# A change to a kernel

A Trainium2 kernel in Tile. Each change is traced through the code before it is run; then its result is given, and at the end why.

## The inputs

From the reference program:

~~~python
D_MODEL = 1024
BATCH = 1
SEQ = 256
DEPTH = 2
CONV_DIM = 512
CONV_WIDTH = 3
NSA_HEADS = 8
NSA_GROUPS = 2
HEADS_PER_GROUP = NSA_HEADS // NSA_GROUPS
HEAD_DIM = 64
ROT_DIM = HEAD_DIM // 4
ROPE_THETA = 500000.0
CMP_BLOCK = 32
CMP_STRIDE = 16
CMP_HIDDEN = 256
SLC_BLOCK = 64
N_SELECT = 16
WINDOW = 512
MEM_LEN = 256
MEM_HEADS = 4
MEM_HEAD_DIM = 128
D_FF = 2816
Q_BLOCK = 128
EPS = 1e-6
NEG = -1e30
BIG = 1e30
SPLIT_SIZES = (CONV_DIM, CONV_DIM, CONV_DIM, NSA_HEADS * HEAD_DIM, 6 * NSA_GROUPS * HEAD_DIM, 3 * NSA_HEADS, MEM_HEADS * MEM_HEAD_DIM, 3 * D_MODEL)
MIX_IN = 3 * CONV_DIM + NSA_HEADS * HEAD_DIM + 6 * NSA_GROUPS * HEAD_DIM + 3 * NSA_HEADS + MEM_HEADS * MEM_HEAD_DIM + 3 * D_MODEL
kernel_name = 'hybrid_conv_nsa_memory_macaron_block'
~~~

The reference program's inputs, by name, type and shape:

~~~text
x: float32 [1, 256, 1024]
mem: float32 [1, 256, 1024]
positions: int32 [1, 256]
ffn1_norm_pre: float32 [2, 1024]
ffn1_norm_post: float32 [2, 1024]
ffn1_w_in: float32 [2, 1024, 5632]
ffn1_w_out: float32 [2, 2816, 1024]
mix_norm_pre: float32 [2, 1024]
mix_norm_post: float32 [2, 1024]
mem_norm: float32 [2, 1024]
w_mix_in: float32 [2, 1024, 6424]
conv_w: float32 [2, 3, 512]
cmp_pos_k: float32 [2, 32, 64]
cmp_pos_v: float32 [2, 32, 64]
cmp_k_w1: float32 [2, 2048, 256]
cmp_k_b1: float32 [2, 256]
cmp_k_w2: float32 [2, 256, 64]
cmp_v_w1: float32 [2, 2048, 256]
cmp_v_b1: float32 [2, 256]
cmp_v_w2: float32 [2, 256, 64]
w_mem_kv: float32 [2, 1024, 1024]
w_branch_conv: float32 [2, 512, 1024]
w_branch_nsa: float32 [2, 512, 1024]
w_branch_mem: float32 [2, 512, 1024]
w_mix_out: float32 [2, 1024, 1024]
ffn2_norm_pre: float32 [2, 1024]
ffn2_norm_post: float32 [2, 1024]
ffn2_w_in: float32 [2, 1024, 5632]
ffn2_w_out: float32 [2, 2816, 1024]
~~~

## The kernel

This version passes the check below. Parts that the changes do not touch are left out, as marked.

~~~python
import math
from contextlib import ExitStack
import concourse.bass as bass
import concourse.tile as tile
from concourse import mybir
from concourse._compat import with_exitstack
from concourse.masks import make_identity
import concourse._compat as _compat
def _warn_once_fixed(msg, *args, **kwargs):
    kwargs.pop("level", None)
    pass
_compat.warn_once_per_call_stack = _warn_once_fixed
_compat.log.warn_once_per_call_stack = _warn_once_fixed
try:
    import concourse.bass as _b
    _b.log.warn_once_per_call_stack = _warn_once_fixed
except Exception:
    pass
F32 = mybir.dt.float32
F32R = mybir.dt.float32r
I32 = mybir.dt.int32
AF = mybir.ActivationFunctionType
OP = mybir.AluOpType
AX = mybir.AxisListType
P = 128
D = 1024
DEPTH = 2
DFF = 2816
EPS = 1e-6
NEG = -1e30
LEAD = 3
AHEAD = 4
LOADS = 7
WBUFS = 8
MBUFS = 7
ORDER = 0, 2, 1
ATT_0 = 6
STEPS = 1
START = 2
TAIL = 3
WARM = 7, 2, 2
FIRST = 2
FRONT = True
GAINS = 2
RAWBUFS = 4
GBUFS = 19
TBUFS = 8
ABUFS = 6
LANES = 4
NORM_B, NORM_C = 1, 1
AWAY, BACK, SPLIT = 1, 4, 12
DBUFS = 8
CMP = 4
ATT_A, ATT_B, ATT_C, ATT_D, ATT_T = 1, 3, 2, 5, 10
CHAINS = 3, 5
STAGED = 8
PACE, PACED = 9, ("nsa", "memory")
PRE = ("ffn1_norm_pre", "mix_norm_pre", "ffn2_norm_pre", "mem_norm")
INV_FREQ = [float.fromhex(v) for v in (
    "0x1.0p+0", "0x1.8d275ep-3", "0x1.341190p-5", "0x1.ddee9cp-8",
    "0x1.72ba44p-10", "0x1.1f91f0p-12", "0x1.be2188p-15", "0x1.5a0f4ep-17")]
def _pieces(value, bits, count):
    out = []
    for _ in range(count):
        e = math.floor(math.log2(abs(value)))
        q = 2.0 ** (e - bits + 1)
        piece = math.floor(value / q) * q
        out.append(piece)
        value -= piece
        if value == 0.0:
            break
    return out
class Nothing:
    def __getattr__(self, name):
        return self
    def __call__(self, *args, **kwargs):
        return self
    def __getitem__(self, key):
        return self
    def __iter__(self):
        return iter((1, 1))
def view(ap, off, dims):
    if isinstance(ap, Nothing):
        return ap
    return bass.AP(tensor=ap.tensor, offset=ap.offset + off, ap=[list(ap.ap[0])] + [list(d) for d in dims])
def f32(ap):
    return ap.bitcast(F32)
def trunk_kernel(tc: tile.TileContext, a, out: bass.AP):
    with ExitStack() as ctx:
        def pool(name, bufs, **kw):
            return ctx.enter_context(tc.tile_pool(name=name, bufs=bufs, **kw))
# ... lines 92 to 101 left out
def program(nc, pools, a, out, plan):
# ... lines 103 to 105 left out
    class Small:
        @staticmethod
        def tile(shape, dt, name, bufs=None):
            n = 1
            for d in shape[1:]:
                n *= d
            if bufs is not None:
                return sp_pool.tile(shape, dt, name=name, bufs=bufs)
            if n <= 8:
                return sp_pool.tile(shape, dt, name=name, tag="n", bufs=24)
            return sp_pool.tile(shape, dt, name=name, tag="m", bufs=MBUFS)
    sp = Small
    def bank(name):
        return psa.tile([P, 512], F32, name=name, tag="a")
    def tbank():
        return pst.tile([P, 512], F32, name="pt", tag="t")
    def gtile(name, dt=F32):
        return gp.tile([P, 1024], dt, name=name, tag="g")
    def ttile(name, dt=F32):
        return tp.tile([P, 520], dt, name=name, tag="tmp")
    x = [consts.tile([P, D], F32, name=f"x{t}") for t in range(2)]
    idle = ttile("idle", F32R)
    nc.vector.memset(f32(idle[:, :512]), 0.0)
    def keep_clock(count):
        ps = bank("idle")
        for _ in range(count):
            nc.tensor.matmul(ps, lhsT=idle[:, :P], rhs=idle[:, :512], start=True, stop=True)
    if WARM[0]:
        keep_clock(WARM[0])
    first = consts.tile([16, P], F32, name="first")
    nc.scalar.dma_start(first, a[PRE[0]].rearrange("l (k p) -> (l k) p", p=P))
    for half in range(2):
        sl = slice(half * 512, (half + 1) * 512)
        nc.sync.dma_start(x[0][:, sl], a["x"][0, 0:P, sl])
    ident = consts.tile([P, P], F32, name="ident")
    if not dry:
        make_identity(nc, ident)
    ident_r = consts.tile([P, P], F32R, name="ident_r")
    nc.vector.tensor_copy(ident_r, ident)
    mhalf = consts.tile([P, 1], F32, name="mhalf")
    nc.gpsimd.memset(mhalf, -0.5)
    gT = consts.tile([P, 64], F32, name="gT")
    gt_ps = tbank()
    nc.tensor.transpose(gt_ps[:, :16], first, ident[0:16, 0:16])
    nc.vector.tensor_copy(gT[:, 0:16], gt_ps[:, :16])
    def other_gains():
        rest = ttile("rest")
        for i in range(3):
            nc.gpsimd.dma_start(rest[i * 16:(i + 1) * 16, 0:P], a[PRE[i + 1]].rearrange("l (k p) -> (l k) p", p=P))
        def turn():
            pt = tbank()
            nc.tensor.transpose(pt[:, :48], rest[0:48, 0:P], ident[0:48, 0:48])
            nc.vector.tensor_copy(gT[:, 16:64], pt[:, :48])
        later(STAGED, turn)
    now = [0]
    order, found, ready = [], {}, {}
    free = {"raw": RAWBUFS, "w": WBUFS, "g": GAINS}
    loads, splits = [], []
    deferred = []
    serial = [0]
    def ask(kind, key, parts=None):
        if dry:
            if key not in found:
                found[key] = [now[0], kind, key, parts, 0]
                order.append(found[key])
            found[key][4] += 1
            return nc if kind == "g" else [nc, nc]
        if key not in ready:
            fetch(key)
        return ready[key]
    def unit(key, parts):
        hi, lo = ask("w", key, parts)
        later(0, lambda: drop("w", key))
        return hi, lo
    def drop(kind, key):
        if not dry:
            left[key] -= 1
            if left[key] == 0:
                free[kind] += 1
    def gain(name, l, t):
        return ask("g", (name, l, t))
    def load(item):
        _, kind, key, parts, _ = item
        if kind == "g":
            free["g"] -= 1
            g = gbp.tile([P, D], F32, name="gB")
            nc.sync.dma_start(g, a[key[0]][key[1]].partition_broadcast(P))
            ready[key] = g
            return
        free["raw"] -= 1
        raw = rawp.tile([P, 1024], F32, name="raw")
        segments = []
        for off, step, name, l, k0, nk, c0, n, gains in parts:
            dims = [[step, nk], [1, n]] if nk > 1 else [[1, n]]
            if name == "w_branch_nsa":
                for g in range(2):
                    src = a[name][l, g * 256 + k0 * 64:g * 256 + (k0 + nk) * 64, c0:c0 + n]
                    if nk > 1:
                        src = src.rearrange("(i d) n -> d i n", d=64)
                    nc.sync.dma_start(view(raw[g * 64:(g + 1) * 64], off, dims), src)
            elif step < 0:
                dims = [[n, 2], [1, n]]
                src = a[name][l, k0 * P:(k0 + 1) * P, :].rearrange("p (h c) -> p h c", h=2)[:, :, c0:c0 + n]
                nc.sync.dma_start(view(raw, off, dims), src)
                segments.append([off + n, n, None if gains is None else gain_col(gains, l, k0)])
            else:
                src = a[name][l, k0 * P:(k0 + nk) * P, c0:c0 + n]
                if nk > 1:
                    src = src.rearrange("(k p) n -> p k n", p=P)
                nc.sync.dma_start(view(raw, off, dims), src)
            for i in range(nk):
                segments.append([off + i * step, n, None if gains is None else gain_col(gains, l, k0 + i)])
        segments.sort(key=lambda v: v[0])
        merged = []
        for seg in segments:
            if merged and merged[-1][2] == seg[2] and merged[-1][0] + merged[-1][1] == seg[0]:
                merged[-1][1] += seg[1]
            else:
                merged.append(seg)
        splits.append((item, raw, merged))
    def split_unit():
        item, raw, segments = splits.pop(0)
        free["w"] -= 1
        hi = wp.tile([P, 1024], F32R, name="whi")
        lo = wp.tile([P, 1024], F32R, name="wlo")
        for off, n, col in segments:
            h, w, v = hi[:, off:off + n], lo[:, off:off + n], raw[:, off:off + n]
            if col is None:
                nc.scalar.copy(h, v)
                nc.vector.tensor_sub(w, v, f32(h))
            else:
                g = gT[:, col:col + 1]
                nc.scalar.activation(h, v, AF.Copy, scale=g)
                nc.vector.scalar_tensor_tensor(w, v, g, f32(h), op0=OP.mult, op1=OP.subtract)
        ready[item[2]] = [hi, lo]
        free["raw"] += 1
    def gain_col(name, l, k):
        return PRE.index(name) * 16 + l * 8 + k
    def prefetch():
        if dry:
            return
        while splits and splits[0][0][0] <= now[0] + AHEAD and free["w"] > 0:
            split_unit()
        if now[0] == 0 and not prologue:
            prologue.append(True)
            for _ in range(FIRST):
                load(loads.pop(0))
            nc.sync.dma_start(x[1], a["x"][0, P:2 * P, :])
        room = {"raw": True, "g": True}
        for item in list(loads):
            if item[0] > now[0] + LOADS or not any(room.values()):
                break
            kind = "g" if item[1] == "g" else "raw"
            room[kind] = room[kind] and free[kind] > 0
            if room[kind]:
                load(item)
                loads.remove(item)
    def fetch(key):
        while key not in ready:
            if splits and (splits[0][0][2] == key or free["raw"] == 0):
                split_unit()
            else:
                item = loads.pop(0)
                if item[1] == "g" and item[2] != key:
                    raise RuntimeError(f"no room for {key} before {item[2]}")
                load(item)
                if item[1] != "g":
                    continue
    def advance():
        now[0] += 1
        for item in sorted([d for d in deferred if d[0] <= now[0]], key=lambda d: d[:2]):
            deferred.remove(item)
            item[2]()
        prefetch()
    def later(delay, fn):
        serial[0] += 1
        deferred.append((now[0] + delay, serial[0], fn))
    prologue = []
    left = {}
    if not dry:
        loads.extend(plan)
        left.update({item[2]: item[4] for item in plan})
    def mm3(ps, xh, xl, wh, wl, start, stop, skip=False):
        nc.tensor.matmul(ps, lhsT=xh, rhs=wh, start=start, stop=False, skip_group_check=skip)
        nc.tensor.matmul(ps, lhsT=xh, rhs=wl, start=False, stop=False, skip_group_check=skip)
        nc.tensor.matmul(ps, lhsT=xl, rhs=wh, start=False, stop=stop, skip_group_check=skip)
    def product(hT, name, l, cols, gains):
        ps = [bank("acc") for _ in cols]
        for k in range(8):
            parts = [(0, -1, name, l, k, 1, cols[0][0], cols[0][1], gains)]
            hi, lo = unit((name, l, cols[0][0], k), parts)
            off = 0
            for (_, n), p in zip(cols, ps):
                mm3(p[:, :n], hT[0][:, k], hT[1][:, k], hi[:, off:off + n], lo[:, off:off + n], k == 0, k == 7)
                off += n
            yield 0
        return ps
    def product2(ps, x2, hi, lo, n, k0, first, last):
        for kk in range(2):
            k = k0 + kk
            mm3(ps[:, :n], x2[0][:, k], x2[1][:, k], hi[:, kk * n:(kk + 1) * n], lo[:, kk * n:(kk + 1) * n],
                first and kk == 0, last and kk == 1)
    def halves(hT, name, l, parts, gains):
        ps = bank("acc")
        width = sum(n for _, n in parts)
        for u in range(4):
            hi, lo = unit((name, l, parts[0][0], u), [(i * n, width, name, l, 2 * u, 2, c, n, gains)
                                                      for i, (c, n) in enumerate(parts)])
            product2(ps, hT, hi, lo, width, 2 * u, u == 0, u == 3)
            yield 0
        return ps
    def evac_split(hi, lo, ps, scale=None):
        if scale is None:
            nc.scalar.copy(hi, ps)
            nc.vector.tensor_sub(lo, ps, f32(hi))
        else:
            nc.scalar.activation(hi, ps, AF.Copy, scale=scale)
            nc.vector.scalar_tensor_tensor(lo, ps, scale, f32(hi), op0=OP.mult, op1=OP.subtract)
    def transpose4(src, c0, n=4):
        pt = tbank()
        for j in range(n):
            nc.tensor.transpose(pt[:, j * P:(j + 1) * P], src[:, c0 + j * P:c0 + (j + 1) * P], ident)
        return pt
    def turn(src, n, finish, wait):
        c, f = n // P, n // 4
        make = gtile if n > 512 else ttile
        blocks = make("blocks")
        nc.vector.transpose(blocks[:, :n], view(src, 0, [[32, 4], [P, c], [1, 32]]))
        there = dram.tile([P, 1024], F32, name="there", tag="d")
        def away():
            for q in range(4):
                nc.gpsimd.dma_start(there[:, q * f:(q + 1) * f].rearrange("(p j) f -> j p f", j=32),
                                    blocks[q * 32:(q + 1) * 32, :n].rearrange("j (p f) -> j p f", p=4))
        moved = []
        def back():
            moved.append(make("moved"))
            nc.gpsimd.dma_start(moved[0][:, :n], there[:, :n])
        later(AWAY, away)
        later(BACK, back)
        later(wait, lambda: finish(view(moved[0], 0, [[32, c], [f, 4], [1, 32]])))
    def quarters(ap, c):
        return ap if dry else ap.rearrange("p (c q i) -> p c q i", c=c, q=4)
    def turn_beside(src, n, put, wait=SPLIT):
        def split(mv):
            hi, lo = gtile("turnhi", F32R), gtile("turnlo", F32R)
            hv, lv = quarters(hi[:, :n], n // P), quarters(lo[:, :n], n // P)
            nc.scalar.copy(hv, mv)
            nc.vector.tensor_sub(lv, mv, f32(hv))
            put(hi, lo)
        turn(src, n, split, wait)
    def rstd(halves):
        ss = sp.tile([P, 2], F32, name="ss2")
        for i in range(2):
            junk = ttile("junk")
            nc.scalar.activation(junk[:, :512], halves[i], AF.Square, accum_out=ss[:, i:i + 1])
        v = sp.tile([P, 1], F32, name="nv")
        nc.vector.scalar_tensor_tensor(v, ss[:, 0:1], D * EPS, ss[:, 1:2], op0=OP.add, op1=OP.add)
        r = sp.tile([P, 1], F32, name="nr")
        nc.gpsimd.tensor_tensor(r, v, mhalf, op=OP.pow)
        return r
    def transpose_split(h, scale, hi, lo, half):
        pt = transpose4(h, half * 512)
        evac_split(hi[:, half * 512:(half + 1) * 512], lo[:, half * 512:(half + 1) * 512], pt, scale)
    def tokens_last(hi, lo):
        r = "p (k t) -> p k t"
        return hi.rearrange(r, k=8), lo.rearrange(r, k=8)
    def prenorm(src, warm=False):
        hi, lo = gtile("hThi", F32R), gtile("hTlo", F32R)
        for half in range(2):
            transpose_split(src, None, hi, lo, half)
            if warm and WARM[1 + half]:
                keep_clock(WARM[1 + half])
        r = rstd([src[:, 0:512], src[:, 512:1024]])
        rs = sp.tile([P, 4], F32, name="rs", bufs=6)
        nc.gpsimd.tensor_scalar(rs[:, 0:1], r, 32.0, None, op0=OP.mult)
        nc.gpsimd.tensor_scalar(rs[:, 1:2], r, 16.0, None, op0=OP.mult)
        nc.gpsimd.tensor_tensor(rs[:, 2:3], rs[:, 0:1], rs[:, 1:2], op=OP.mult)
        nc.gpsimd.tensor_scalar(rs[:, 3:4], r, 4.0, None, op0=OP.mult)
        yield NORM_B
        return tokens_last(hi, lo), [rs[:, i:i + 1] for i in range(4)]
    def postnorm(y, t, key, factor, last=False):
        g = gain(*key)
        r = rstd(y)
        tmp = [ttile(f"pn{i}") for i in range(2)]
        for i in range(2):
            sl = slice(i * 512, (i + 1) * 512)
# ... lines 392 to 400 left out
    def output(y, name, l, count, lhs, between=None):
        steps = [[(k, 0), (k, 1)] for k in range(count)]
        if TAIL:
            steps[-TAIL:] = [[(k, 0)] for k in range(count - TAIL, count)]
            steps[-1] += [(k, 1) for k in range(count - TAIL, count)]
        for n, step in enumerate(steps):
            if between is not None:
                between(n)
            for k, i in step:
                hi, lo = unit((name, l, k), [(0, 0, name, l, k, 1, 0, 1024, None)])
                sl = slice(i * 512, (i + 1) * 512)
                xh, xl = lhs(k)
                mm3(y[i], xh, xl, hi[:, sl], lo[:, sl], k == 0, k == count - 1)
            yield 0
    def ffn(t, l, which):
        w_in, w_out = f"ffn{which}_w_in", f"ffn{which}_w_out"
        hT, (_, r_half, r2_half, _) = yield from prenorm(x[t], t == 0 and l == 0 and which == 1)
        gT, wide = [None] * 3, [None]
        def gate(j, n, pa, pb):
            th = ttile("th")
            nc.scalar.activation(th[:, :n], pa[:, :n], AF.Tanh, scale=r_half)
            nc.vector.scalar_tensor_tensor(th[:, :n], th[:, :n], 1.0, pa[:, :n], op0=OP.add, op1=OP.mult)
            if j % 2 == 0:
                wide[0] = gtile("wide")
            both, c0 = wide[0], j % 2 * 512
            nc.vector.scalar_tensor_tensor(both[:, c0:c0 + n], th[:, :n], r2_half, pb[:, :n], op0=OP.mult, op1=OP.mult)
            if j % 2 == 1:
                turn_beside(both, c0 + n, lambda hi, lo: gT.__setitem__(j // 2, (hi, lo)))
        pre = f"ffn{which}_norm_pre"
        for j in range(5):
            pa, pb = yield from product(hT, w_in, l, [(j * 512, 512), (DFF + j * 512, 512)], pre)
            gate(j, 512, pa, pb)
        ps = yield from halves(hT, w_in, l, [(2560, 256), (DFF + 2560, 256)], pre)
        gate(5, 256, ps[:, 0:256], ps[:, 256:512])
        y = [bank("y0"), bank("y1")]
        def between(k):
            if k == 4 and t == 0 and which == 1:
                begin_layer(l)
        def lhs(k):
            c = (k % 8) * P
            return [v[:, c:c + P] for v in gT[k // 8]]
        yield from output(y, w_out, l, 22, lhs, between)
        yield from postnorm(y, t, (f"ffn{which}_norm_post", l, t), 0.5, which == 2 and l == DEPTH - 1)
    dmask = consts.tile([P, P], F32, name="dmask")
    cmadd = consts.tile([P, 2, 16], F32, name="cmadd")
    cm01 = consts.tile([P, 2, 16], F32, name="cm01")
    bmask = consts.tile([P, 8], F32, name="bmask")
    gmask = consts.tile([P, 2], F32, name="gmask")
    cosT = consts.tile([P, 2, 8], F32, name="cosT")
    sinT = consts.tile([P, 2, 8], F32, name="sinT")
    smallT = consts.tile([P, 96], F32, name="smallT")
    vz = [consts.tile([P, 1024], F32R, name=f"vz{t}") for t in range(2)]
    def setup():
        other_gains()
        nc.gpsimd.memset(dmask, 0.0)
        nc.gpsimd.affine_select(dmask, dmask, pattern=[[-1, P]], compare_op=OP.is_ge, fill=NEG,
                                base=0, channel_multiplier=1)
        nc.gpsimd.memset(cmadd, 0.0)
        nc.gpsimd.memset(cm01, 1.0)
        for t in range(2):
# ... lines 461 to 469 left out
        nc.vector.tensor_reduce(gmask, view(bmask, 0, [[1, 2], [2, 4]]), axis=AX.X, op=OP.add)
        for t in range(2):
            nc.gpsimd.memset(f32(vz[t]), 0.0)
        posi = consts.tile([P, 2], I32, name="posi")
        nc.gpsimd.dma_start(posi, a["positions"].rearrange("o (t p) -> p (o t)", p=P))
        posf = consts.tile([P, 2], F32, name="posf")
        nc.vector.tensor_copy(posf, posi)
        freq = consts.tile([P, 8], F32, name="freq")
        for j, v in enumerate(INV_FREQ):
            nc.gpsimd.memset(freq[:, j:j + 1], v)
        ang = consts.tile([P, 16], F32, name="ang")
        for t in range(2):
            nc.vector.tensor_scalar(ang[:, t * 8:(t + 1) * 8], freq, posf[:, t:t + 1], None, op0=OP.mult)
        kk = consts.tile([P, 16], F32, name="kk")
        kh = consts.tile([P, 16], F32, name="kh")
# ... lines 485 to 494 left out
        lim = 3.1415925
        nc.vector.tensor_scalar(ang, ang, lim, -lim, op0=OP.min, op1=OP.max)
        nc.scalar.activation(sinT.rearrange("p t j -> p (t j)"), ang, AF.Sin)
        nc.scalar.activation(kk, ang, AF.Sin, scale=0.5)
        nc.vector.tensor_mul(kk, kk, kk)
        nc.vector.tensor_scalar(cosT.rearrange("p t j -> p (t j)"), kk, -2.0, 1.0, op0=OP.mult, op1=OP.add)
        stage = ttile("stage")
        for l in range(DEPTH):
            b = l * 48
# ... lines 504 to 508 left out
        def turn():
            pt = tbank()
            nc.tensor.transpose(pt[:, :96], stage[0:96, 0:P], ident[0:96, 0:96])
            nc.vector.tensor_copy(smallT, pt[:, :96])
        later(STAGED, turn)
    shared = {}
    def begin_layer(l):
        if l == 0:
            setup()
        S = shared[l] = {"ymem": None, "ynsa": [None] * 2, "o": [None] * 2, "parts": [0, 0],
                         "om": [None] * 2, "mparts": 0, "KC": None,
                         "kd": [None] * 2, "gt": [None] * 2, "QT": [None] * 2, "qm": [None] * 2}
        add(("mem", l), memory(l))
    def memory(l):
        S = shared[l]
        H = []
        for mt in range(2):
            m = gtile("m")
            nc.sync.dma_start(m, a["mem"][0, mt * P:(mt + 1) * P, :])
            yield 3
            H.append((yield from prenorm(m)))
        yield 6
        ps = [bank("acc") for _ in range(2)]
        def products(c0):
            for u in range(4):
                hi, lo = unit(("w_mem_kv", l, c0, u), [(0, 512, "w_mem_kv", l, 2 * u, 2, c0, 512, "mem_norm")])
                for mt in range(2):
                    product2(ps[mt], H[mt][0], hi, lo, 512, 2 * u, u == 0, u == 3)
                yield 1
        yield from products(0)
        ks = [ttile("ks") for _ in range(2)]
        for mt in range(2):
            nc.scalar.activation(ks[mt][:, :512], ps[mt], AF.Copy, scale=H[mt][1][0])
        yield 2
        ps = [bank("acc") for _ in range(2)]
# ... lines 544 to 546 left out
        for mt in range(2):
            pt = transpose4(ks[mt], 0)
            v = pt.rearrange("p (h m) -> p h m", h=4)
            evac_split(S["km"][0][:, :, mt * P:(mt + 1) * P], S["km"][1][:, :, mt * P:(mt + 1) * P], v)
        yield from products(512)
        S["vm"] = []
        for mt in range(2):
            vm = gtile("vm", F32R)
            evac_split(vm[:, 0:512], vm[:, 512:1024], ps[mt], H[mt][1][0])
            S["vm"].append(vm)
    def rope(src, n, t, write):
        A = sp.tile([P, n, 2, 8], F32, name=f"ra{n}")
        B = sp.tile([P, n, 2, 8], F32, name=f"rb{n}")
        c = view(cosT, t * 8, [[0, n], [0, 2], [1, 8]])
        s = view(sinT, t * 8, [[0, n], [0, 2], [1, 8]])
        nc.gpsimd.tensor_tensor(A, src, c, op=OP.mult)
        nc.gpsimd.tensor_tensor(B, src, s, op=OP.mult)
        write(A, B)
    def kv_first(t, l, ps, r):
        S = shared[l]
        if t == 0:
            S["G"] = [ttile(f"G{i}") for i in range(2)]
            S["KT"] = (gtile("KTh", F32R), gtile("KTl", F32R))
        kvs = ttile("kvs")
        v = kvs[:, 0:384].rearrange("p (x c) -> p x c", x=2)
        src = ps[:, 0:256].rearrange("p (x c) -> p x c", x=2)
        nc.scalar.activation(v[:, :, 0:128], src, AF.Copy, scale=r[0])
        nc.vector.tensor_scalar(v[:, :, 128:192], src[:, :, 0:64], r[0], None, op0=OP.mult)
        kd = ttile("kd")
        S["kd"][t] = kd
        dup_in(kd, 0, ps, 256, r)
        vpad(t, 0, ps, 384, r)
        def turn():
            pt = tbank()
            for i in range(2):
                nc.tensor.transpose(pt[:, i * 256:i * 256 + P], kvs[:, i * 192:i * 192 + 128], ident)
                nc.tensor.transpose(pt[:, i * 256 + P:i * 256 + 2 * P], kvs[:, i * 192 + 64:i * 192 + 192], ident)
            for i in range(2):
                G = S["G"][i]
                for half in range(2):
                    col = t * P + 1 - half
                    pr = slice(64 * half, 64 * half + 64)
                    for g in range(2):
                        which = g if half == 0 else 1 - g
                        eng = nc.scalar.copy
                        eng(G[pr, g * 260 + col:g * 260 + col + P],
                            pt[pr, i * 256 + which * P:i * 256 + (which + 1) * P])
        later(2, turn)
    def dup_in(kd, var, ps, c0, r):
        nc.scalar.activation(view(kd, var * 256, [[128, 2], [64, 2], [1, 64]]),
                             view(ps, c0, [[64, 2], [0, 2], [1, 64]]), AF.Copy, scale=r[0])
    def vpad(t, var, ps, c0, r):
        hi = view(vz[t], var * 512, [[192, 2], [1, 64]])
        lo = view(vz[t], var * 512 + 256, [[192, 2], [1, 64]])
        src = view(ps, c0, [[64, 2], [1, 64]])
        evac_split(hi, lo, src, r[0])
    def kv_second(t, l, ps, r):
        S = shared[l]
# ... lines 605 to 607 left out
        gt = sp.tile([P, 24], F32, name="gt", bufs=2)
# ... lines 609 to 611 left out
        def write(A, B):
            for half in range(2):
                dst = view(kd, half * 8, [[128, 4], [64, 2], [1, 8]])
                ia = view(A, half * 8, [[16, 4], [0, 2], [1, 8]])
                ib = view(B, (1 - half) * 8, [[16, 4], [0, 2], [1, 8]])
                nc.gpsimd.tensor_tensor(dst, ia, ib, op=OP.add if half else OP.subtract)
        rope(view(kd, 0, [[128, 4], [8, 2], [1, 8]]), 4, t, write)
        def turn():
            pt = transpose4(kd, 0).rearrange("p (v k) -> p v k", v=4)
            kth = S["KT"][0].rearrange("p (v k) -> p v k", v=4)
            ktl = S["KT"][1].rearrange("p (v k) -> p v k", v=4)
            evac_split(kth[:, :, t * P:(t + 1) * P], ktl[:, :, t * P:(t + 1) * P], pt)
        later(3, turn)
    def q_part(t, l, ps, r):
        S = shared[l]
# ... lines 627 to 629 left out
        qr = sp.tile([P, 8, 16], F32, name="qr")
        def write(A, B):
            nc.gpsimd.tensor_tensor(qr[:, :, 0:8], A[:, :, 0, :], B[:, :, 1, :], op=OP.subtract)
            nc.gpsimd.tensor_tensor(qr[:, :, 8:16], A[:, :, 1, :], B[:, :, 0, :], op=OP.add)
        rope(view(qs, 0, [[64, 8], [8, 2], [1, 8]]), 8, t, write)
        qe = gtile("qe", F32R)
        QT = [gtile("QT0", F32R), gtile("QT1", F32R)]
# ... lines 637 to 641 left out
            def go():
                for half in range(2):
                    pt = tbank()
                    for j in range(4):
                        c = half * 4 + j
                        nc.tensor.transpose(pt[:, j * P:(j + 1) * P].bitcast(F32R), qe[:, c * P:(c + 1) * P], ident_r)
                    dst = QT[i][:, half * 512:(half + 1) * 512]
                    nc.scalar.copy(dst, pt)
                if i == 0:
                    nc.scalar.copy(e[:, :, 0, 0:16], qr)
                    nc.vector.tensor_sub(e[:, :, 1, 0:16], qr, f32(e[:, :, 0, 0:16]))
# ... lines 653 to 655 left out
    def recip_gate(sums, n, gate):
        r = sp.tile([P, n], F32, name=f"rg{n}")
        nc.vector.tensor_scalar(r, sums, 1e-30, None, op0=OP.max)
        nc.vector.reciprocal(r, r)
        if gate is not None:
            nc.vector.tensor_mul(r, r, gate)
        return r
    def values(t, var, g):
        c = var * 512 + g * 128
        return vz[t][:, c:c + 128], vz[t][:, c + 256:c + 384]
    def softmax_part(s3, dg, sums, place):
        n = s3.shape[1] if not dry else 1
        nc.vector.tensor_tensor(dg, dg, view(dmask, 0, [[0, n], [1, P]]), op=OP.add)
        nm = sp.tile([P, n], F32, name=f"nm{n}")
        nc.vector.tensor_reduce(nm, s3, axis=AX.X, op=OP.max, negate=True)
        for i in range(n):
            dst, k = place(i)
            nc.scalar.activation(dst, s3[:, i], AF.Exp, bias=nm[:, i:i + 1], accum_out=sums[:, k:k + 1])
    def attend_values(t, l, parts):
        def put(hi, lo):
            def go():
                for n, (half, kt, var, g) in enumerate(parts):
                    ph, pl = [v[:, half * 512:(half + 1) * 512] for v in (hi, lo)]
                    c = var * 512 + g * 128
                    vh, vl = vz[kt][:, c:c + 128], vz[kt][:, c + 256:c + 384]
                    accumulate(t, l, 1 / len(parts), [(vh, ph), (vh, pl), (vl, ph)])
            later(ATT_D, go)
        return put
    def nsa_first(l, g):
        S = shared[l]
        QT = S["QT"][0][1]
        sums = sp.tile([P, 8], F32, name="sums")
# ... lines 688 to 697 left out
            def place(c):
                k = c % 2 * 4 + u * 2 + c // 2
                return p[:, k * P:(k + 1) * P], k
# ... lines 701 to 709 left out
    def nsa_second(l, var, g):
        S = shared[l]
        QT = S["QT"][1][1]
        KT = [k.rearrange("p (v k) -> p v k", v=4) for k in S["KT"]]
        sums = sp.tile([P, 4], F32, name="sums")
# ... lines 715 to 732 left out
    def accumulate(t, l, share, products):
        S = shared[l]
        first = S["o"][t] is None
        if first:
            S["o"][t] = bank("o")
        o = S["o"][t]
        S["parts"][t] += share
        closing = S["parts"][t] == CHAINS[t]
        for n, (st, mv) in enumerate(products):
            nc.tensor.matmul(o, lhsT=st, rhs=mv, start=(first and (n == 0)),
                             stop=(closing and n == len(products) - 1), skip_group_check=True)
        if closing:
            y = gtile("ynsa", F32R)
            evac_split(y[:, 0:512], y[:, 512:1024], o)
            S["ynsa"][t] = y
    def compress(l, i):
        S = shared[l]
        nm = "kv"[i]
        w2s = sp.tile([P, 2, 64], F32, name="w2s")
        nc.gpsimd.dma_start(w2s, a[f"cmp_{nm}_w2"][l].rearrange("(k p) d -> p k d", p=P))
        G = S["G"][i]
        base = l * 48
        F = ttile("F")
# ... lines 756 to 761 left out
        FHL = gtile("FHL", F32R)
        Fr = FHL.rearrange("p (m v n) -> p m v n", m=16, v=2)
        nc.scalar.copy(Fr[:, :, 0], Fv)
        nc.vector.tensor_sub(Fr[:, :, 1], Fv, f32(Fr[:, :, 0]))
        yield 2
        z = bank("z")
        w1 = f"cmp_{nm}_w1"
        for u in range(4):
            hi, lo = unit((w1, l, u), [(0, 256, w1, l, 4 * u, 4, 0, 256, None)])
            for mm in range(4):
                m = 4 * u + mm
                c = mm * 256
                nc.tensor.matmul(z[0:64, 0:256], lhsT=FHL[:, m * 64:(m + 1) * 64], rhs=hi[:, c:c + 256],
                                 start=(m == 0), stop=False, skip_group_check=True)
                nc.tensor.matmul(z[0:32, 0:256], lhsT=FHL[:, m * 64:m * 64 + 32], rhs=lo[:, c:c + 256],
                                 start=False, stop=(m == 15), skip_group_check=True)
            yield 1
        zc = ttile("zc")
        nc.scalar.copy(zc[0:64, 0:256], z[0:64, 0:256])
        yield 1
        zt = tbank()
# ... lines 783 to 785 left out
        zs = sp.tile([P, 2, 32], F32, name="zs")
# ... lines 787 to 790 left out
        u1 = sp.tile([P, 2, 32], F32, name="u1")
        nc.vector.tensor_mul(u1, zs, zs)
        nc.vector.tensor_scalar(u1, u1, 0.044715, 1.0, op0=OP.mult, op1=OP.add)
        nc.vector.tensor_mul(u1, u1, zs)
        nc.scalar.activation(u1, u1, AF.Tanh, scale=math.sqrt(2.0 / math.pi))
        nc.vector.tensor_scalar(u1, u1, 0.5, 0.5, op0=OP.mult, op1=OP.add)
        nc.vector.tensor_mul(u1, u1, zs)
        if i == 0:
            w2r = ttile("w2r", F32R)
            wh = w2r[:, 0:256].rearrange("p (k v d) -> p k v d", k=2, v=2)
            wl = w2r[:, 256:512].rearrange("p (k v d) -> p k v d", k=2, v=2)
            src = view(w2s, 0, [[64, 2], [0, 2], [1, 64]])
            nc.scalar.copy(wh, src)
            nc.vector.tensor_sub(wl, src, f32(wh))
            gh = sp.tile([P, 2, 32], F32R, name="gh")
            gl = sp.tile([P, 2, 32], F32R, name="gl")
# ... lines 807 to 813 left out
            kc = sp.tile([P, 2, 32], F32R, name="kc", bufs=1)
            evac_split(kc[:, :, 0:16], kc[:, :, 16:32], ps[:, 0:32].rearrange("p (g n) -> p g n", g=2))
            S["KC"] = kc
        else:
            wh = sp.tile([P, 2, 64], F32R, name="w2vh")
            wl = sp.tile([P, 2, 64], F32R, name="w2vl")
# ... lines 820 to 832 left out
            vs = sp.tile([P, 64], F32, name="vs")
            nc.scalar.copy(vs[0:96], ps[0:96, 0:64])
            vf = sp.tile([P, 64], F32R, name="vf")
            nc.scalar.copy(vf[0:96], vs[0:96])
            vlo = sp.tile([P, 64], F32, name="vlo")
            nc.vector.tensor_sub(vlo[64:96], vs[64:96], f32(vf[64:96]))
            vst = sp.tile([P, 128], F32R, name="vst", bufs=1)
# ... lines 840 to 846 left out
    def cmp_attention(t, l):
        S = shared[l]
        QT = S["QT"][t][0]
# ... lines 850 to 855 left out
        sc = sp.tile([P, 8, 16], F32, name="sc")
        nc.vector.tensor_tensor(sc, s4[:, :, 1], view(cmadd, t * 16, [[0, 8], [1, 16]]), op=OP.add)
        nc.vector.tensor_tensor(sc, sc, s4[:, :, 0], op=OP.add)
        nm = sp.tile([P, 8], F32, name="nmc")
        nc.vector.tensor_reduce(nm, sc, axis=AX.X, op=OP.max, negate=True)
        nc.vector.tensor_tensor(sc, sc, view(nm, 0, [[1, 8], [0, 16]]), op=OP.add)
        nc.scalar.activation(sc, sc, AF.Exp)
        nc.vector.tensor_tensor(sc, sc, view(cm01, t * 16, [[0, 8], [1, 16]]), op=OP.mult)
        sm = sp.tile([P, 8], F32, name="smc")
# ... lines 865 to 871 left out
        pt = tbank()
# ... lines 873 to 879 left out
    def mem_query(t, l, ps, r):
        S = shared[l]
        qs = ttile("qms")
        nc.scalar.activation(qs[:, :512], ps, AF.Copy, scale=r[0])
        def turn():
            pt = transpose4(qs, 0)
            qT = gtile("qmT", F32R)
            evac_split(qT[:, 0:512], qT[:, 512:1024], pt)
            S["qm"][t] = qT
            if t == 1:
                S["ymT"] = [gtile("ymemh", F32R), gtile("ymeml", F32R)]
                for u in range(2):
                    add(("memory", l), mem_attention(l, u), True)
        later(2, turn)
    def mem_attention(l, u):
        S = shared[l]
        kmh, kml = S["km"]
        scale = 128.0 ** -0.5
        p = gtile("pm")
        sums = sp.tile([P, 4], F32, name="sumsm")
        for t in range(2):
# ... lines 901 to 908 left out
            nm = sp.tile([P, 2], F32, name="nmm")
# ... lines 910 to 916 left out
        r = sp.tile([P, 4], F32, name="rm")
# ... lines 918 to 943 left out
    def conv_part(t, l, u_s, c_ps, r):
        S = shared[l]
# ... lines 946 to 948 left out
        def turn():
            pt = transpose4(v, 0)
            vT = tp.tile([P, 4, 130], F32, name="vT", tag="tmp")
            if t == 0:
                nc.gpsimd.memset(vT[:, :, 0:2], 0.0)
                S["carry"] = sp.tile([P, 4, 2], F32, name="carry", bufs=1)
            else:
                nc.gpsimd.tensor_copy(vT[:, :, 0:2], S["carry"])
            nc.scalar.copy(vT[:, :, 2:130], pt.rearrange("p (c s) -> p c s", c=4))
            if t == 0:
                nc.gpsimd.tensor_copy(S["carry"], vT[:, :, 128:130])
            base = l * 48 + 32
            for c in range(4):
# ... lines 962 to 965 left out
                nc.vector.scalar_tensor_tensor(dst, vT[:, c, 0:128], w[0], dst, op0=OP.mult, op1=OP.add)
        later(2, turn)
        return cT
    def conv_out(cT, b_ps, r, put):
        bs = ttile("bs")
        nc.scalar.activation(bs[:, :512], b_ps, AF.Copy, scale=r[0])
        def turn():
            pt = transpose4(bs, 0)
            nc.vector.tensor_tensor(cT[:, :512], cT[:, :512], pt, op=OP.mult)
            y = gtile("yconv", F32R)
            nc.scalar.copy(y[:, 0:512], cT[:, :512])
            nc.vector.tensor_sub(y[:, 512:1024], cT[:, :512], f32(y[:, 0:512]))
            put(y)
        later(2, turn)
    def branch(yT, name, l, n0):
        ps = bank("br")
        for u in range(2):
            hi, lo = unit((name, l, n0, u), [(0, 512, name, l, 2 * u, 2, n0, 512, None)])
            product2(ps, yT, hi, lo, 512, 2 * u, u == 0, u == 1)
            yield 0
        return ps
    pending, lanes, counts, paced = [], [], {}, [0]
    def add(key, task, front=False):
        counts[key] = counts.get(key, 0) + 1
        if front and FRONT:
            n = sum(1 for k, _ in pending if k[0] == key[0])
            pending.insert(n, (key, task))
        else:
            pending.append((key, task))
    def background():
        while pending and len(lanes) < LANES and (pending[0][0][0] not in PACED or now[0] >= paced[0]):
            key, task = pending.pop(0)
            if key[0] in PACED:
                paced[0] = now[0] + PACE
            lanes.append([now[0], key, task])
        for lane in lanes:
            if lane[0] <= now[0]:
# ... lines 1003 to 1007 left out
                return True
        return False
    def done(key):
        return counts.get(key, 0) == 0
    def mixer(t, l):
        S = shared[l]
        hT, r = yield from prenorm(x[t])
        pre = "mix_norm_pre"
        def columns(c0, n=512):
            return halves(hT, "w_mix_in", l, [(c0, n)], pre)
        ps = yield from columns(2048)
        kv_first(t, l, ps, r)
        ps = yield from columns(2560, 280)
        kv_second(t, l, ps, r)
        def squeeze():
            for i in range(2):
                add(("cmp", l), compress(l, i))
        if t == 1:
            later(1, squeeze)
        ps = yield from columns(1536)
        q_part(t, l, ps, r)
        def attend():
            for g in range(2):
                if t == 0:
                    add(("nsa", l, t), nsa_first(l, g))
                else:
                    for var in range(2):
                        add(("nsa", l, t), nsa_second(l, var, g))
        later(ATT_0, attend)
        ps = yield from columns(2840)
        mem_query(t, l, ps, r)
        ps = yield from columns(0)
        u_s = ttile("us")
        nc.scalar.activation(u_s[:, :512], ps, AF.Copy, scale=r[0])
        ps = yield from columns(1024)
        cT = conv_part(t, l, u_s, ps, r)
        ps = yield from columns(512)
        made = []
        conv_out(cT, ps, r, made.append)
        merged = gtile("merged")
        for b in ORDER:
            name = ("w_branch_conv", "w_branch_nsa", "w_branch_mem")[b]
            for n in range(2):
                pg = yield from columns(3352 + b * 1024 + n * 512)
                th = ttile("gth")
                nc.scalar.activation(th[:, :512], pg, AF.Tanh, scale=r[1])
                if b == 2:
                    yield ("until", lambda: S["ymem"] is not None)
                    yT = [v.rearrange("p (k s) -> p k s", k=4)[:, :, t * P:(t + 1) * P] for v in S["ymT"]]
                else:
                    if b == 1:
                        yield ("until", lambda: S["ynsa"][t] is not None)
                    both = (made[0] if b == 0 else S["ynsa"][t]).rearrange("p (v k s) -> p v k s", v=2, k=4)
                    yT = (both[:, 0], both[:, 1])
                pb = yield from branch(yT, name, l, n * 512)
                dst = merged[:, n * 512:(n + 1) * 512]
                if b == ORDER[0]:
                    nc.vector.scalar_tensor_tensor(dst, th[:, :512], 1.0, pb, op0=OP.add, op1=OP.mult)
                else:
                    nc.vector.scalar_tensor_tensor(th[:, :512], th[:, :512], 1.0, pb, op0=OP.add, op1=OP.mult)
                    nc.vector.tensor_add(dst, dst, th[:, :512])
        yield NORM_C
        mh, ml = gtile("mThi", F32R), gtile("mTlo", F32R)
        for half in range(2):
            transpose_split(merged, 0.5, mh, ml, half)
        mT = tokens_last(mh, ml)
        yield NORM_B
        y = [bank("y0"), bank("y1")]
        yield from output(y, "w_mix_out", l, 8, lambda k: (mT[0][:, k], mT[1][:, k]))
        yield from postnorm(y, t, ("mix_norm_post", l, t), 1.0)
    def stream(t):
        for l in range(DEPTH):
            yield from ffn(t, l, 1)
            yield from mixer(t, l)
            yield from ffn(t, l, 2)
    streams = [stream(0), stream(1)]
    resume, blocked, steps, live = [0, START], [None, None], [0, 0], [True, True]
    prefetch()
    while any(live):
        for t in range(2):
            if blocked[t] is not None and blocked[t]():
                blocked[t] = None
        able = [t for t in range(2) if live[t] and blocked[t] is None and resume[t] <= now[0]]
        if not able or (able == [0] and live[1] and steps[0] - steps[1] >= LEAD):
            background()
            advance()
            continue
        if len(able) == 2:
            t = 0 if steps[0] - steps[1] < LEAD else 1
        else:
            t = able[0]
        try:
            got = next(streams[t])
        except StopIteration:
            live[t] = False
            continue
        if isinstance(got, tuple):
            blocked[t] = got[1]
        elif got:
            resume[t] = now[0] + got
        else:
            steps[t] += 1
            for _ in range(STEPS):
# ... lines 1111 to 1113 left out
_INS = ['x', 'mem', 'positions', 'ffn1_norm_pre', 'ffn1_norm_post', 'ffn1_w_in', 'ffn1_w_out',
        'mix_norm_pre', 'mix_norm_post', 'mem_norm', 'w_mix_in', 'conv_w',
        'cmp_pos_k', 'cmp_pos_v', 'cmp_k_w1', 'cmp_k_b1', 'cmp_k_w2', 'cmp_v_w1', 'cmp_v_b1', 'cmp_v_w2',
        'w_mem_kv', 'w_branch_conv', 'w_branch_nsa', 'w_branch_mem', 'w_mix_out',
        'ffn2_norm_pre', 'ffn2_norm_post', 'ffn2_w_in', 'ffn2_w_out']
def kernel(**inputs):
# ... lines 1120 to 1126 left out
    for name in _INS:
        v = _np.ascontiguousarray(inputs[name])
        arrays[f"in_{name}_dram"] = v
        args[name] = nc.dram_tensor(f"in_{name}_dram", v.shape, _mybir.dt.from_np(v.dtype),
                                    kind="ExternalInput").ap()
    o = nc.dram_tensor("out_0_dram", (1, 256, 1024), F32, kind="ExternalOutput").ap()
# ... lines 1133 to 1137 left out
~~~

## The check

Each version is built for the chip and then run in the instruction-level simulator with its race detector on. The run must end, and the outputs must be finite and agree with the reference within bounds. A version can fail by a data race, a semaphore race, a deadlock, NaN or inf, wrong values, a read of memory that it has not written, or a refusal by the build. The simulator fills memory that was never written with NaN and refuses most reads of bytes that still belong to an earlier tile. Tile gives a tile its slot at its first write; tiles of one tag take their slots in the order in which the code first writes them, while other ready work may be reordered; a deadlock over slots is found when the kernel is built.

## Change 1, to the kernel above

~~~diff
--- before.py
+++ after.py
@@ -194,8 +194,8 @@
             return
         free["raw"] -= 1
         raw = rawp.tile([P, 1024], F32, name="raw")
-        segments = []
-        for off, step, name, l, k0, nk, c0, n, gains in parts:
+        width = 0
+        for off, step, name, l, k0, nk, c0, n in parts:
             dims = [[step, nk], [1, n]] if nk > 1 else [[1, n]]
             if name == "w_branch_nsa":
                 for g in range(2):
@@ -207,40 +207,23 @@
                 dims = [[n, 2], [1, n]]
                 src = a[name][l, k0 * P:(k0 + 1) * P, :].rearrange("p (h c) -> p h c", h=2)[:, :, c0:c0 + n]
                 nc.sync.dma_start(view(raw, off, dims), src)
-                segments.append([off + n, n, None if gains is None else gain_col(gains, l, k0)])
+                width = max(width, off + 2 * n)
             else:
                 src = a[name][l, k0 * P:(k0 + nk) * P, c0:c0 + n]
                 if nk > 1:
                     src = src.rearrange("(k p) n -> p k n", p=P)
                 nc.sync.dma_start(view(raw, off, dims), src)
-            for i in range(nk):
-                segments.append([off + i * step, n, None if gains is None else gain_col(gains, l, k0 + i)])
-        segments.sort(key=lambda v: v[0])
-        merged = []
-        for seg in segments:
-            if merged and merged[-1][2] == seg[2] and merged[-1][0] + merged[-1][1] == seg[0]:
-                merged[-1][1] += seg[1]
-            else:
-                merged.append(seg)
-        splits.append((item, raw, merged))
+            width = max(width, off + (nk - 1) * step + n)
+        splits.append((item, raw, width))
     def split_unit():
-        item, raw, segments = splits.pop(0)
+        item, raw, n = splits.pop(0)
         free["w"] -= 1
         hi = wp.tile([P, 1024], F32R, name="whi")
         lo = wp.tile([P, 1024], F32R, name="wlo")
-        for off, n, col in segments:
-            h, w, v = hi[:, off:off + n], lo[:, off:off + n], raw[:, off:off + n]
-            if col is None:
-                nc.scalar.copy(h, v)
-                nc.vector.tensor_sub(w, v, f32(h))
-            else:
-                g = gT[:, col:col + 1]
-                nc.scalar.activation(h, v, AF.Copy, scale=g)
-                nc.vector.scalar_tensor_tensor(w, v, g, f32(h), op0=OP.mult, op1=OP.subtract)
+        nc.scalar.copy(hi[:, :n], raw[:, :n])
+        nc.vector.tensor_sub(lo[:, :n], raw[:, :n], f32(hi[:, :n]))
         ready[item[2]] = [hi, lo]
         free["raw"] += 1
-    def gain_col(name, l, k):
-        return PRE.index(name) * 16 + l * 8 + k
     def prefetch():
         if dry:
             return
@@ -289,10 +272,10 @@
         nc.tensor.matmul(ps, lhsT=xh, rhs=wh, start=start, stop=False, skip_group_check=skip)
         nc.tensor.matmul(ps, lhsT=xh, rhs=wl, start=False, stop=False, skip_group_check=skip)
         nc.tensor.matmul(ps, lhsT=xl, rhs=wh, start=False, stop=stop, skip_group_check=skip)
-    def product(hT, name, l, cols, gains):
+    def product(hT, name, l, cols):
         ps = [bank("acc") for _ in cols]
         for k in range(8):
-            parts = [(0, -1, name, l, k, 1, cols[0][0], cols[0][1], gains)]
+            parts = [(0, -1, name, l, k, 1, cols[0][0], cols[0][1])]
             hi, lo = unit((name, l, cols[0][0], k), parts)
             off = 0
             for (_, n), p in zip(cols, ps):
@@ -305,11 +288,11 @@
             k = k0 + kk
             mm3(ps[:, :n], x2[0][:, k], x2[1][:, k], hi[:, kk * n:(kk + 1) * n], lo[:, kk * n:(kk + 1) * n],
                 first and kk == 0, last and kk == 1)
-    def halves(hT, name, l, parts, gains):
+    def halves(hT, name, l, parts):
         ps = bank("acc")
         width = sum(n for _, n in parts)
         for u in range(4):
-            hi, lo = unit((name, l, parts[0][0], u), [(i * n, width, name, l, 2 * u, 2, c, n, gains)
+            hi, lo = unit((name, l, parts[0][0], u), [(i * n, width, name, l, 2 * u, 2, c, n)
                                                       for i, (c, n) in enumerate(parts)])
             product2(ps, hT, hi, lo, width, 2 * u, u == 0, u == 3)
             yield 0
@@ -363,16 +346,21 @@
         r = sp.tile([P, 1], F32, name="nr")
         nc.gpsimd.tensor_tensor(r, v, mhalf, op=OP.pow)
         return r
-    def transpose_split(h, scale, hi, lo, half):
+    def transpose_split(h, hi, lo, half, scale=None, gains=None):
         pt = transpose4(h, half * 512)
+        if gains is not None:
+            hf = ttile("hf")
+            nc.vector.tensor_tensor(view(hf, 0, [[P, 4], [1, P]]), view(pt, 0, [[P, 4], [1, P]]),
+                                    view(gT, gains + half * 4, [[1, 4], [0, P]]), op=OP.mult)
+            pt = hf[:, :512]
         evac_split(hi[:, half * 512:(half + 1) * 512], lo[:, half * 512:(half + 1) * 512], pt, scale)
     def tokens_last(hi, lo):
         r = "p (k t) -> p k t"
         return hi.rearrange(r, k=8), lo.rearrange(r, k=8)
-    def prenorm(src, warm=False):
+    def prenorm(src, name, l, warm=False):
         hi, lo = gtile("hThi", F32R), gtile("hTlo", F32R)
         for half in range(2):
-            transpose_split(src, None, hi, lo, half)
+            transpose_split(src, hi, lo, half, gains=PRE.index(name) * 16 + l * 8)
             if warm and WARM[1 + half]:
                 keep_clock(WARM[1 + half])
         r = rstd([src[:, 0:512], src[:, 512:1024]])
@@ -407,14 +395,14 @@
             if between is not None:
                 between(n)
             for k, i in step:
-                hi, lo = unit((name, l, k), [(0, 0, name, l, k, 1, 0, 1024, None)])
+                hi, lo = unit((name, l, k), [(0, 0, name, l, k, 1, 0, 1024)])
                 sl = slice(i * 512, (i + 1) * 512)
                 xh, xl = lhs(k)
                 mm3(y[i], xh, xl, hi[:, sl], lo[:, sl], k == 0, k == count - 1)
             yield 0
     def ffn(t, l, which):
         w_in, w_out = f"ffn{which}_w_in", f"ffn{which}_w_out"
-        hT, (_, r_half, r2_half, _) = yield from prenorm(x[t], t == 0 and l == 0 and which == 1)
+        hT, (_, r_half, r2_half, _) = yield from prenorm(x[t], f"ffn{which}_norm_pre", l, t == 0 and l == 0 and which == 1)
         gT, wide = [None] * 3, [None]
         def gate(j, n, pa, pb):
             th = ttile("th")
@@ -426,11 +414,10 @@
             nc.vector.scalar_tensor_tensor(both[:, c0:c0 + n], th[:, :n], r2_half, pb[:, :n], op0=OP.mult, op1=OP.mult)
             if j % 2 == 1:
                 turn_beside(both, c0 + n, lambda hi, lo: gT.__setitem__(j // 2, (hi, lo)))
-        pre = f"ffn{which}_norm_pre"
         for j in range(5):
-            pa, pb = yield from product(hT, w_in, l, [(j * 512, 512), (DFF + j * 512, 512)], pre)
+            pa, pb = yield from product(hT, w_in, l, [(j * 512, 512), (DFF + j * 512, 512)])
             gate(j, 512, pa, pb)
-        ps = yield from halves(hT, w_in, l, [(2560, 256), (DFF + 2560, 256)], pre)
+        ps = yield from halves(hT, w_in, l, [(2560, 256), (DFF + 2560, 256)])
         gate(5, 256, ps[:, 0:256], ps[:, 256:512])
         y = [bank("y0"), bank("y1")]
         def between(k):
@@ -451,7 +438,6 @@
     smallT = consts.tile([P, 96], F32, name="smallT")
     vz = [consts.tile([P, 1024], F32R, name=f"vz{t}") for t in range(2)]
     def setup():
-        other_gains()
         nc.gpsimd.memset(dmask, 0.0)
         nc.gpsimd.affine_select(dmask, dmask, pattern=[[-1, P]], compare_op=OP.is_ge, fill=NEG,
                                 base=0, channel_multiplier=1)
@@ -526,12 +512,12 @@
             m = gtile("m")
             nc.sync.dma_start(m, a["mem"][0, mt * P:(mt + 1) * P, :])
             yield 3
-            H.append((yield from prenorm(m)))
+            H.append((yield from prenorm(m, "mem_norm", l)))
         yield 6
         ps = [bank("acc") for _ in range(2)]
         def products(c0):
             for u in range(4):
-                hi, lo = unit(("w_mem_kv", l, c0, u), [(0, 512, "w_mem_kv", l, 2 * u, 2, c0, 512, "mem_norm")])
+                hi, lo = unit(("w_mem_kv", l, c0, u), [(0, 512, "w_mem_kv", l, 2 * u, 2, c0, 512)])
                 for mt in range(2):
                     product2(ps[mt], H[mt][0], hi, lo, 512, 2 * u, u == 0, u == 3)
                 yield 1
@@ -767,7 +753,7 @@
         z = bank("z")
         w1 = f"cmp_{nm}_w1"
         for u in range(4):
-            hi, lo = unit((w1, l, u), [(0, 256, w1, l, 4 * u, 4, 0, 256, None)])
+            hi, lo = unit((w1, l, u), [(0, 256, w1, l, 4 * u, 4, 0, 256)])
             for mm in range(4):
                 m = 4 * u + mm
                 c = mm * 256
@@ -980,7 +966,7 @@
     def branch(yT, name, l, n0):
         ps = bank("br")
         for u in range(2):
-            hi, lo = unit((name, l, n0, u), [(0, 512, name, l, 2 * u, 2, n0, 512, None)])
+            hi, lo = unit((name, l, n0, u), [(0, 512, name, l, 2 * u, 2, n0, 512)])
             product2(ps, yT, hi, lo, 512, 2 * u, u == 0, u == 1)
             yield 0
         return ps
@@ -1011,10 +997,9 @@
         return counts.get(key, 0) == 0
     def mixer(t, l):
         S = shared[l]
-        hT, r = yield from prenorm(x[t])
-        pre = "mix_norm_pre"
+        hT, r = yield from prenorm(x[t], "mix_norm_pre", l)
         def columns(c0, n=512):
-            return halves(hT, "w_mix_in", l, [(c0, n)], pre)
+            return halves(hT, "w_mix_in", l, [(c0, n)])
         ps = yield from columns(2048)
         kv_first(t, l, ps, r)
         ps = yield from columns(2560, 280)
@@ -1069,7 +1054,7 @@
         yield NORM_C
         mh, ml = gtile("mThi", F32R), gtile("mTlo", F32R)
         for half in range(2):
-            transpose_split(merged, 0.5, mh, ml, half)
+            transpose_split(merged, mh, ml, half, scale=0.5)
         mT = tokens_last(mh, ml)
         yield NORM_B
         y = [bank("y0"), bank("y1")]
@@ -1080,6 +1065,7 @@
             yield from ffn(t, l, 1)
             yield from mixer(t, l)
             yield from ffn(t, l, 2)
+    later(STAGED, other_gains)
     streams = [stream(0), stream(1)]
     resume, blocked, steps, live = [0, START], [None, None], [0, 0], [True, True]
     prefetch()
~~~

### Trace

1. The diff in order.
   - `load`: parts tuples go from nine fields to eight; the segment list becomes one integer `width`.
   - `split_unit`: one `copy` into `hi[:, :n]` and one `tensor_sub` into `lo[:, :n]`; `gain_col` goes.
   - `product`, `halves`: lose `gains`.
   - `transpose_split`: arguments reordered; new tile `hf` (tag `tmp`) and a vector multiply of `pt` (PSUM, tag `t`) by a view of `gT`.
   - `prenorm`: takes `name, l`.
   - `output`, `memory`, `compress`, `branch`: shorter parts. `ffn`, `mixer`: `pre` removed.
   - `setup`: `other_gains()` removed, replaced by `later(STAGED, other_gains)` before the streams.
   - `merged` call: `scale=0.5` by keyword.

2. Does each parts tuple have eight fields, as `for off, step, name, l, k0, nk, c0, n in parts` unpacks? `product` gives (0, -1, name, l, k, 1, c, n), eight. `halves` gives eight, as do `output`, `memory`, `compress` and `branch`. No other printed `unit` call exists. The unprinted lines of `compress` and `memory` are unchanged by the diff. Arity agrees.

3. Does `width` cover only bytes that the DMAs write?
   - `product`: step -1, n = 512. The DMA dims `[[512, 2], [1, 512]]` write columns 0 to 1023. `width` becomes 1024, then max(1024, 0 + 0·(-1) + 512) = 1024.
   - `halves` with one 512 column: step 512, nk 2, writing 0 to 1023; width 512 + 512 = 1024.
   - `halves` with 280: step 280, writing 0 to 559; width 560. The product reads `kk * 280` up to 560.
   - `halves` with two 256 parts: part 0 writes 0–255 and 512–767 (width 768); part 1 writes 256–511 and 768–1023 (width 1024). No hole.
   - `compress`: step 256, nk 4; width 3·256 + 256 = 1024, all written.
   - `output`: step 0, nk 1, n 1024; width 1024.
   - `w_branch_nsa`: partitions 0–63 and 64–127 are each written over 0 to 1023; width 1024.
   
   No column of `raw` is read unwritten, and no consumer reads past `n`. The loop's `n` in `load` and the unpacked `n` in `split_unit` belong to different functions.

4. Is the bookkeeping still right? `splits` keeps `(item, raw, width)`, and `prefetch` and `fetch` read only `splits[0][0]`, the item. The `free` counters change at the same places. It closes.

5. Which gain does the multiply use? The gains load as "(l k) p" and are transposed, so column i·16 + l·8 + k of `gT` holds, in partition p, the gain for feature k·128 + p. `transpose4(h, half * 512)` puts features (half·4 + j)·128 + p into partition p of columns j·128 onward. The view starts at `gains + half * 4` with dims `[[1, 4], [0, P]]`, so block j takes column PRE.index·16 + l·8 + half·4 + j. For `mem_norm`, l = 1, half = 1 that is 48 + 8 + 4 + j = 60 to 63, the last columns of the 64. Index and bounds are right.

6. Is the algebra the same? Formerly the weight row of feature d was multiplied by g[d]; now column d of the activation is. Every product on `hT` or `H` in `ffn`, `mixer` and `memory` formerly passed that norm's name, so no ungained consumer exists. `rstd` still reads `src`, not the gained copy. The product x·g is rounded to fp32 in `hf` before the hi/lo split, an error at fp32 level. `output`, `branch` and `compress` had None before and have no gain now. The `merged` call gives `gains=None` and keeps scale 0.5 in both halves of `evac_split`.

7. Is the new instruction legal? It runs on VectorE with one PSUM input, one SBUF input and an fp32 SBUF output. The Trainium skill's PSUM page allows at most one tensor input from PSUM on VectorE; there is exactly one. All operands start at partition 0 with dim 0 over 128 rows, and later dims stay in the row: 512 of `hf`'s 520 columns, 512 of the bank. The innermost zero step has the form that `view(nm, 0, [[1, 8], [0, 16]])` already takes in a vector `tensor_tensor`. Then `evac_split` reads `hf[:, :512]` from SBUF, fully written. The `copy` on ScalarE and the following `tensor_sub` are joined by the tile dependencies on `hf` and `hi`.

8. Does `gT` in `transpose_split` name the right object? `ffn` makes a local `gT` list, but `transpose_split` is a sibling function, so its name resolves to the `consts` tile in `program`. In the dry pass `view` returns its `Nothing` argument, and slicing that also works.

9. Who writes `gT` before each read? Columns 0–15 are copied from `gt_ps` before any stream starts; `ffn1` prenorms of both layers read just those. Columns 16–63 come from `turn`, registered at step 8 and run at step 16. The first readers are `mem_norm` and `mix_norm_pre`. `begin_layer(0)` is called at k = 4 of `output` for t = 0, after 5·8 + 4 = 44 yields of stream 0. The advance lines after `steps[t] += 1` are left out, but a step with `STEPS` = 1 is meant to advance the clock once. On that reading `now` exceeds 40 by then, with about 24 steps to spare. Once code order is right, Tile tracks the read after write.

10. Can `hf` run out of `tmp` slots? `TBUFS` is 8. In the warm prenorm only `idle` is live besides `hf`. `rest` is held from step 8 to 16, when only an occasional `th` and stream 1's nearby short tiles occur. In later prenorms `hf` comes just before the two `junk` tiles, with no allocation of long-lived `tmp` tiles between. In the mixer for t = 1 the tiles counted here as live beside `hf` are `G0`, `G1`, `kvs`, `kd` and two `ks`, taken as six at most; the printed lines make others too, such as `qms` and `us`, whose overlap is not traced. On that count one `hf` at a time fits. `hf` holds its slot while `hi` or `lo` waits for a `g` slot, but the `g` slot that they need likely comes free from earlier code, without a later `tmp` tile. With a free slot no cycle forms, though unprinted lines keep this from being a full count.

11. Does removing `other_gains` from `setup` strand anything? `stage` and its own `turn` stay, and `rest` is filled by three DMAs covering rows 0–47, the rows that are transposed. Removing the local `pre` leaves no printed use in `ffn` or `mixer`.

12. No fault was found. The riskiest new access is the read of `gT` columns 16–63 through a raw view; `later(STAGED, other_gains)` closes it by writing them near step 16, well ahead of `begin_layer(0)`. The residual doubt is slot pressure on `tmp` from `hf`. The forecast is that the version passes.

Verdict before the run: it passes the check (chance of passing: 88 in 100).

### Result

The version passed the check.

## Why change 1 passed

A near version read memory that it had not written, or went out of bounds:

~~~text
RuntimeError: Attempt to read data for sbuf tensor gT_111 (id: 13) accessed memory that's uninitialized
~~~

From that version to this one:

~~~diff
--- before.py
+++ after.py
@@ -439,5 +439,4 @@
     vz = [consts.tile([P, 1024], F32R, name=f"vz{t}") for t in range(2)]
     def setup():
-        other_gains()
         nc.gpsimd.memset(dmask, 0.0)
         nc.gpsimd.affine_select(dmask, dmask, pattern=[[-1, P]], compare_op=OP.is_ge, fill=NEG,
@@ -1067,4 +1066,5 @@
             yield from mixer(t, l)
             yield from ffn(t, l, 2)
+    later(STAGED, other_gains)
     streams = [stream(0), stream(1)]
     resume, blocked, steps, live = [0, START], [None, None], [0, 0], [True, True]
~~~

The place that could break is the order in code between the writer and the first reader of `gT` columns 16 to 63. The change moves the gain onto the activations, so `prenorm` now reads those columns itself. `begin_layer` adds `memory(l)`, which reaches `prenorm(m, "mem_norm", l)` after `yield 3`.

The near version called `other_gains()` inside `setup`, so its `turn`, which writes the columns, ran `STAGED` = 8 steps later. The transpose was thus emitted about five steps after the read. Its run stopped on uninitialized `gT_111`; the message names no instruction, and this `mem_norm` read is the likely one.

Here `later(STAGED, other_gains)` is registered at step 0: the loads are issued at step 8 and `turn` runs at 16, long before `begin_layer(0)`.

The kernel before the change had the late call too. There the gains were first used in `split_unit`: `w_mem_kv` is asked for 3+1+3+1+6 = 14 steps into `memory`, so `AHEAD` = 4 normally puts its split near step 10, after 8.

The rule is the check's: most reads of unwritten bytes are refused, this VectorE multiply's read of `gT` among them, and Tile orders a reader only behind writes already emitted in the code. Columns 0–15 are copied up front.

On a chip. No chip run of this version is shown, and a pass in the simulator leaves that open.

The trace in hindsight. Step 9 decided it, and step 12 named the right access and line.

One false number in step 9: k = 4 is reached "after 5·8 + 4 = 44 yields". Those 44 only bring stream 0 to `output`; k = 4 follows four more, so 48, not counting the `NORM_B` wait. The spare is then at least 32 steps rather than "about 24".

Step 9 did not trace the old place of the call, where the 3-step wait in `memory` meets the 8-step `STAGED`.

Step 9 rested on the left-out lines after `for _ in range(STEPS):`. Step 10's "six at most" was a guess at which tiles overlap; the pass settles that `hf` causes no slot deadlock here, but not that count.

To carry over. When a scale moves from a late-used operand, such as prefetched weights, to an early one, recompute in emission steps when its table is written and when the new first reader comes, including delays queued by `later` and background tasks.
